# A change to a kernel

A Trainium2 kernel in raw Bass. Each change is traced through the code before it is run; then its result is given, and at the end why.

## The inputs

From the reference program:

~~~python
D_MODEL = 1024
BATCH = 1
SEQ = 256
DEPTH = 2
HEAD_DIM = 64
N_ATTN_HEADS = 8
N_KV_HEADS = 2
GQA_GROUP = N_ATTN_HEADS // N_KV_HEADS
ATTN_WIDTH = N_ATTN_HEADS * HEAD_DIM
KV_WIDTH = N_KV_HEADS * HEAD_DIM
ROPE_DIM = HEAD_DIM // 4
ROPE_THETA = 500000.0
DILATED_PATTERNS = ((128, 1), (512, 4), (2048, 16))
ATTN_BLOCK = 128
SSM_HEAD_DIM = 64
SSM_HEADS = 16
SSM_INNER = SSM_HEADS * SSM_HEAD_DIM
SSM_GROUPS = 2
D_STATE = 128
CONV_WIDTH = 4
CHUNK = 128
CONV_CH = SSM_INNER + 2 * SSM_GROUPS * D_STATE
MIX_WIDTH = ATTN_WIDTH + SSM_INNER
Q_END = ATTN_WIDTH
K_END = Q_END + KV_WIDTH
V_END = K_END + KV_WIDTH
Z_END = V_END + SSM_INNER
XBC_END = Z_END + CONV_CH
IN_PROJ = XBC_END + SSM_HEADS
FFN_HIDDEN = ((8 * D_MODEL + 3 * 256 - 1) // (3 * 256)) * 256
EPS = 1e-5
DEPTH_2 = 4
N_HEADS = D_MODEL // HEAD_DIM
D_FF = 2816
NORM_EPS = 1e-6
N_MIXERS = 3
REL_BUCKETS = 32
REL_MAX_DIST = 1024
QBLK = 128
A_KV_HEADS = 2
A_WINDOW = 128
B_KV_GROUPS = 4
CMP_LEN = 32
def setup_inputs(seed=0):
    out = dict(first_inputs(seed))
    for name, value in second_inputs(seed + 1).items():
        if name != "x":
            out[name + "_2"] = value
    return out
def setup_inputs(seed=0):
    import zlib
    import numpy as np
    out = dict(_drawn_inputs(seed))
    spreads = {}
    factors = {}
    for name, (base, spread) in spreads.items():
        noise = np.random.default_rng([zlib.crc32(name.encode()), seed]).standard_normal(out[name].shape)
        drawn = base * np.exp(spread * noise) if base else spread * noise
        out[name] = __import__('jax').numpy.asarray(drawn.astype(out[name].dtype))
    for name, factor in factors.items():
        out[name] = (out[name] * factor).astype(out[name].dtype)
    return out
~~~

## The kernel

This version passes the check below. Parts that the changes do not touch are left out, as marked.

~~~python
import math
from contextlib import ExitStack
import numpy as np
import concourse.bass as bass
from concourse import mybir
F32 = mybir.dt.float32
F32R = mybir.dt.float32r
I32 = mybir.dt.int32
ALU = mybir.AluOpType
ACT = mybir.ActivationFunctionType
AX_X = mybir.AxisListType.X
P = 128
SEQ = 256
NT = SEQ // P
D = 1024
KT = D // P
# ... lines 17 to 121 left out
def build_block(nc, T, out, stages):
    a = b = units = pairs = proj = gains = dups = outs = pre = post = 0
    for k, s in enumerate(stages):
        s.k = k
        s.a0, s.b0, s.unit0, s.pair0, s.proj0 = a, b, units, pairs, proj
        s.gain0, s.dup0, s.out0, s.pre, s.post = gains, dups, outs, pre, post
        outs += s.kind != "final"
        pre += s.kind != "final"
# ... lines 130 to 142 left out
    with ctx:
# ... lines 144 to 149 left out
        xT_hi, xT_lo = sb("xT_hi", [P, KT, SEQ], F32R), sb("xT_lo", [P, KT, SEQ], F32R)
# ... lines 151 to 246 left out
        acc = ctx.enter_context(nc.psum_tensor("acc", [P, 4, 512], F32))
# ... lines 248 to 261 left out
        turned, turn_hi, turn_lo = sem("turned"), sem("turn_hi"), sem("turn_lo")
# ... lines 263 to 327 left out
        def hi_slot_a(act, n, width=256, par=None):
# ... lines 329 to 332 left out
            nc.scalar.activation(a_view(hi_a, par)[:, :, 0:width], a_view(raw_a, par)[:, :, 0:width],
                                 ACT.Copy).then_inc(a_hi, 1)
# ... lines 335 to 339 left out
            par = n % 2 if par is None else par
            dve.wait_ge(a_hi, n + 1)
            nc.vector.tensor_tensor(a_view(lo_a, par)[:, :, 0:width], a_view(raw_a, par)[:, :, 0:width],
                                    a_view(hi_a, par)[:, :, 0:width].bitcast(F32), ALU.subtract).then_inc(a_lo, 1)
        def hi_slot_b(act, m, par):
            act.wait_ge(b_full[par], fills(m, par, 16))
            if not isinstance(m, int) or m >= 2:
                act.wait_ge(b_used, m - 1)
            nc.scalar.activation(hi_b[:, par, :], raw_b[:, par, :], ACT.Copy).then_inc(b_hi, 1)
        def lo_slot_b(dve, m, par):
            dve.wait_ge(b_hi, m + 1)
            nc.vector.tensor_tensor(lo_b[:, par, :], raw_b[:, par, :], hi_b[:, par, :].bitcast(F32),
                                    ALU.subtract).then_inc(b_lo, 1)
        def ahead_a(split, eng, n):
            s, i = stage_slot(n)
            if s is not None:
                split(eng, n, 256 if s.kind == "ffn" else slot_words(s, i))
        turn_bank = acc[:, :, :].rearrange("p (t h) (k c) -> p t h k c", t=NT, k=4)
        turn_others = [gu[:, 0, :], gu[:, 1, :], tp[:, 0, :], tp[:, 1, :]]
        def turn_y_pe(pe, L):
            for tt in range(NT):
                pe.wait_ge(yn_ready, 2 * L + tt + 1)
                for kt in range(KT):
                    mm = nc.tensor.transpose(turn_others[kt // 2][:, (kt % 2) * 256 + tt * P:(kt % 2) * 256 + (tt + 1) * P],
                                             y[:, tt, kt * P:(kt + 1) * P], ident)
                    if tt and kt % 2:
                        mm.then_inc(yturned, 1)
        def turn_y_act(act, L, col):
            for q in range(4):
                act.wait_ge(yturned, 4 * L + q + 1)
                for e in range(2):
                    kt = 2 * q + e
                    ins = nc.scalar.activation(oT_hi[:, 4 + kt, :], turn_others[q][:, e * 256:(e + 1) * 256],
                                               ACT.Copy, scale=col(kt))
                ins.then_inc(yturn_hi, 1)
        def turn_y_dve(dve, L, col):
            for q in range(4):
                dve.wait_ge(yturn_hi, 4 * L + q + 1)
                for e in range(2):
                    kt = 2 * q + e
                    ins = nc.vector.scalar_tensor_tensor(oT_lo[:, 4 + kt, :], turn_others[q][:, e * 256:(e + 1) * 256],
                                                         col(kt), oT_hi[:, 4 + kt, :].bitcast(F32), ALU.mult, ALU.subtract)
                ins.then_inc(yturn_lo, 1)
        def col(k, r):
            return cols[:, k, r:r + 1]
        def pre_col(s):
            if s.kind == "hybrid":
                return lambda kt: col(1, 8 * s.layer + kt)
            if s.kind == "ffn" and s.block == 1:
                return lambda kt: col(1, 16 + 8 * s.layer + kt)
            which = 2 if s.kind != "ffn" else 4 * s.half
            r = (s.layer % 2) * 48 + which * 8
            return lambda kt: col(2 + s.layer // 2, r + kt)
        def eps_of(s):
            return EPS1 if s.kind == "hybrid" or (s.kind == "ffn" and s.block == 1) or s.kind == "final" else EPS2
        def post_gain(s):
            return T["norm_g_2"][s.layer, 3 if s.kind != "ffn" else 1 + 4 * s.half]
        def wait_x(eng, s, t, h):
            if s.k:
                eng.wait_ge(x_ready[t], 2 * (s.k - 1) + h + 1)
            elif t == 0 and h == 0:
                eng.wait_ge(loaded, 16 * LOADS)
                eng.wait_ge(setup_dve, 1)
        def keep_warm(n):
            for _ in range(n):
                nc.tensor.matmul(tp[:, 0, 0:P], ident, C("flip"), start=True, stop=True)
        def pre_pe(pe, s):
            for t in range(NT):
                for h in range(2):
                    wait_x(pe, s, t, h)
                    if s.k == 0 and t == 0 and h == 0:
                        pe.wait_ge(bias_row_ready, 1)
                    for kt in range(4 * h, 4 * h + 4):
                        mm = nc.tensor.transpose(turn_bank[:, t, h, kt % 4, :], x[:, t, kt * P:(kt + 1) * P], ident)
                    mm.then_inc(turned, 1)
        def pre_act(act, s):
            col = pre_col(s)
            for t in range(NT):
                for h in range(2):
                    act.wait_ge(turned, 4 * s.pre + 2 * t + h + 1)
# ... lines 420 to 428 stand in the diff
        def square_x(act, s, t):
            wait_x(act, s, t, 1)
            act.drain()
            nc.scalar.activation(junk, x[:, t, :], ACT.Square, scale=D ** -0.5, accum_out=ssx[:, t:t + 1]).then_inc(sq_act, 1)
        def by_t(v):
            return v.rearrange("p (t c) -> p t c", t=NT)
        def rows_act(act, s):
            act.wait_ge(rb_ps, s.pre + 1)
            nc.scalar.activation(rb, tp[:, 1, 0:256], ACT.Copy).then_inc(rb_ready, 1)
# ... lines 438 to 445 stand in the diff
            dve.wait_ge(rstdx_ready, 2 * s.pre + 2)
            if s.kind == "B":
                nc.vector.tensor_scalar(nrstdx, rstdx, -1.0, None, ALU.mult)
            for t in range(NT):
                ins = nc.vector.tensor_scalar(diag[:, t, :], ident, rstdx[:, t:t + 1], None, ALU.mult)
            ins.then_inc(diag_ready, 1)
            if s.kind == "ffn":
                lo_slot_b(dve, s.b0, 0)
            ahead_a(lo_slot_a, dve, s.a0 + 1)
        def rows_pe(pe, s):
            pe.wait_ge(diag_ready, s.pre + 1)
            for t in range(NT):
                mm = nc.tensor.matmul(tp[:, 1, t * P:(t + 1) * P], ones, diag[:, t, :], start=True, stop=True)
            mm.then_inc(rb_ps, 1)
        def added_norm(s):
            return not (s.kind == "hybrid" or (s.kind == "ffn" and s.block == 1))
        def wait_out(eng, s, t, c):
            if 2 * t + c < 3:
                eng.wait_ge(out_done, 3 * s.out0 + 2 * t + c + 1)
            elif s.kind == "ffn":
                eng.wait_ge(b_used, s.b0 + FT)
            else:
                eng.wait_ge(a_used, s.a0 + KINDS[s.kind][1])
        def post_act(act, s):
            if not added_norm(s):
                return
            scale = D ** -0.5 * (2 if s.kind == "ffn" else 1)
            for t in range(NT):
                for c in range(2):
                    wait_out(act, s, t, c)
                    nc.scalar.activation(junk[:, c * 512:(c + 1) * 512], acc[:, 2 * t + c, :], ACT.Square, scale=scale,
                                         accum_out=ssy[:, 2 * t + c:2 * t + c + 1]).then_inc(post_sq, 1)
                act.drain()
        def post_dve(dve, s):
            def half(v, t, c):
                return v[:, t, c * 512:(c + 1) * 512]
            if not added_norm(s):
                for t in range(NT):
                    for c in range(2):
                        wait_out(dve, s, t, c)
                        if s.kind == "ffn":
                            ins = nc.vector.scalar_tensor_tensor(half(x, t, c), acc[:, 2 * t + c, :], rstdx[:, t:t + 1], half(x, t, c),
                                                                 ALU.mult, ALU.add)
                        else:
                            ins = nc.vector.tensor_tensor(half(x, t, c), acc[:, 2 * t + c, :], half(x, t, c), ALU.add)
                        ins.then_inc(x_ready[t], 1)
                return
            e = 4 * s.post
            dve.wait_ge(gain_full, 16 * (s.gain0 + 1))
            for t in range(NT):
                dve.wait_ge(post_sq, e + 2 * t + 1)
                nc.vector.tensor_tensor(half(xn, t, 0), acc[:, 2 * t, :], gain_b[:, 0:512], ALU.mult)
                dve.wait_ge(post_sq, e + 2 * t + 2)
                nc.vector.tensor_tensor(half(xn, t, 1), acc[:, 2 * t + 1, :], gain_b[:, 512:1024], ALU.mult)
                dve.wait_ge(rstdy_ready, 2 * s.post + t + 1)
                dve.drain()
                for c in range(2):
                    nc.vector.scalar_tensor_tensor(half(x, t, c), half(xn, t, c), rstdy[:, t:t + 1], half(x, t, c),
                                                   ALU.mult, ALU.add).then_inc(x_ready[t], 1)
# ... lines 505 to 515 stand in the diff
                                                  start=(part == 0 and e == 0 and kt == 0), stop=(part == 2 and e == 1 and kt == KT - 1))
            return mm
        def ffn_in_pe(pe, s, n, m, pa, pm, first=False):
            pe.wait_ge(a_hi, n + 1)
            if not isinstance(m, int) or m >= 2:
                pe.wait_ge(hid_ready, m - 1)
            w_hi, w_lo = a_view(hi_a, pa), a_view(lo_a, pa)
# ... lines 523 to 528 stand in the diff
                for kt in range(KT):
                    w = w_hi[:, kt, e * P:(e + 1) * P]
                    nc.tensor.matmul(o, w, xT_hi[:, kt, :], start=(kt == 0), stop=False)
                    nc.tensor.matmul(o, w, xT_lo[:, kt, :], start=False, stop=False)
                if e == 0:
                    pe.wait_ge(a_lo, n + 1)
                for kt in range(KT):
                    mm = nc.tensor.matmul(o, w_lo[:, kt, e * P:(e + 1) * P], xT_hi[:, kt, :], start=False, stop=(kt == KT - 1))
            mm.then_inc(a_used, 1)
        def down_pe(lhs_hi, lhs_lo, w_hi, w_lo, start, stop):
            for t in range(NT):
                for c in range(2):
                    for i, (l, w) in enumerate(((lhs_hi, w_hi), (lhs_hi, w_lo), (lhs_lo, w_hi))):
                        mm = nc.tensor.matmul(acc[:, 2 * t + c, :], l[:, t * P:(t + 1) * P], w[:, c * 512:(c + 1) * 512],
                                              start=(start and i == 0), stop=(stop and i == 2))
                    if stop and 2 * t + c < 3:
                        mm.then_inc(out_done, 1)
            return mm
        def ffn_out_pe(pe, m, pm, start=False, stop=False):
            pe.wait_ge(hid_lo, m + 1)
            pe.wait_ge(b_lo, m + 1)
            down_pe(h_hi[:, pm, :], h_lo[:, pm, :], hi_b[:, pm, :], lo_b[:, pm, :], start, stop).then_inc(b_used, 1)
        def ffn_pe(pe, s):
            pre_pe(pe, s)
            ffn_in_pe(pe, s, s.a0, s.b0, s.a0 % 2, 0, first=True)
            ffn_in_pe(pe, s, s.a0 + 1, s.b0 + 1, (s.a0 + 1) % 2, 1)
            ffn_out_pe(pe, s.b0, 0, start=True)
            with pe.Fori(1, FT // 2 - 1) as i:
                for e in range(2):
                    ffn_in_pe(pe, s, 2 * i + (s.a0 + e), 2 * i + (s.b0 + e), (s.a0 + e) % 2, e)
                    ffn_out_pe(pe, 2 * i + (s.b0 + e - 1), 1 - e)
            ffn_in_pe(pe, s, s.a0 + FT - 2, s.b0 + FT - 2, s.a0 % 2, 0)
            ffn_out_pe(pe, s.b0 + FT - 3, 1)
            ffn_in_pe(pe, s, s.a0 + FT - 1, s.b0 + FT - 1, (s.a0 + 1) % 2, 1)
            ffn_last_pe(pe, s)
        def ffn_last_pe(pe, s):
            def bank_pe(pm, t, c, stop):
                w = slice(c * 512, (c + 1) * 512)
                for i, (l, r) in enumerate(((h_hi, hi_b), (h_hi, lo_b), (h_lo, hi_b))):
                    mm = nc.tensor.matmul(acc[:, 2 * t + c, :], l[:, pm, t * P:(t + 1) * P], r[:, pm, w],
                                          start=False, stop=(stop and i == 2))
                return mm
            m = s.b0 + FT - 2
            pe.wait_ge(hid_lo, m + 1)
            pe.wait_ge(b_lo, m + 1)
            for t, c in ((0, 0), (0, 1), (1, 0)):
                bank_pe(0, t, c, False)
            pe.wait_ge(hid_lo, m + 2)
            pe.wait_ge(b_lo, m + 2)
            for c in range(2):
                bank_pe(1, 0, c, True).then_inc(out_done, 1)
            bank_pe(0, 1, 1, False).then_inc(b_used, 1)
            bank_pe(1, 1, 0, True).then_inc(out_done, 1)
            bank_pe(1, 1, 1, True).then_inc(b_used, 1)
        def ffn_tile_act(act, n, m, pa, pm, more_a, more_b):
            act.wait_ge(hid_scaled, m + 1)
            if not isinstance(m, int) or m >= 2:
                act.wait_ge(hid_ready, m - 1)
            nc.scalar.activation(sg[:, pm, :], gs[:, pm, :], ACT.Silu).then_inc(hid_gate, 1)
            act.wait_ge(hid_ready, m + 1)
            if not isinstance(m, int) or m >= 2:
                act.wait_ge(b_used, m - 1)
            nc.scalar.activation(h_hi[:, pm, :], hh32[:, pm, :], ACT.Copy).then_inc(hid_hi, 1)
            if more_a:
                hi_slot_a(act, n + 2, par=pa)
            if more_b:
                hi_slot_b(act, m + 1, 1 - pm)
        def ffn_tile_dve(dve, n, m, pa, pm, more_a, more_b):
            dve.wait_ge(a_used, n + 1)
            nc.vector.tensor_tensor(gs[:, pm, :], gu[:, pm, 0:256], rb, ALU.mult).then_inc(hid_scaled, 1)
            dve.wait_ge(hid_gate, m + 1)
            if not isinstance(m, int) or m >= 2:
                dve.wait_ge(hid_lo, m - 1)
                dve.wait_ge(hid_hi, m - 1)
            nc.vector.tensor_tensor(hh32[:, pm, :], sg[:, pm, :], gu[:, pm, 256:512], ALU.mult).then_inc(hid_ready, 1)
            dve.wait_ge(hid_hi, m + 1)
            nc.vector.tensor_tensor(h_lo[:, pm, :], hh32[:, pm, :], h_hi[:, pm, :].bitcast(F32), ALU.subtract)\
                .then_inc(hid_lo, 1)
            if more_a and more_b:
                lo_slot_a(dve, n + 2, par=pa)
            if more_b:
                lo_slot_b(dve, m + 1, 1 - pm)
        def ffn_tiles(eng, s, tile):
            def pair(i, more_a, end):
                for e in range(2):
                    tile(eng, 2 * i + (s.a0 + e), 2 * i + (s.b0 + e), (s.a0 + e) % 2, e, more_a, not (end and e))
            pair(0, True, False)
            with eng.Fori(1, FT // 2 - 1) as i:
                pair(i, True, False)
            pair(FT // 2 - 1, s.a0 + FT < A_TOTAL, True)
        def ffn_act(act, s):
            pre_act(act, s)
            hi_slot_b(act, s.b0, 0)
            rows_act(act, s)
            ffn_tiles(act, s, ffn_tile_act)
            post_act(act, s)
        def ffn_dve(dve, s):
            pre_dve(dve, s)
            dve.wait_ge(rb_ready, s.pre + 1)
            ffn_tiles(dve, s, ffn_tile_dve)
            post_dve(dve, s)
        def ffn_sync(sp, s):
            if s.block == 1:
                gate, up, down = T["w_gate"][s.layer], T["w_up"][s.layer], T["w_down"][s.layer]
                up0 = 0
            else:
                gate = up = T["ffn_w_in_2"][s.layer, s.half]
                down, up0 = T["ffn_w_out_2"][s.layer, s.half], FF
            gate = gate.rearrange("(k p) n -> p k n", p=P)
            up = up.rearrange("(k p) n -> p k n", p=P)
            def tile(n, m, j, pa, pm):
                dst = a_view(raw_a, pa)
                if not isinstance(n, int) or n >= 2:
                    sp.wait_ge(a_lo, n - 1)
                sp.dma_start(dst[:, :, 0:P], gate[:, :, bass.ds(j * P, P)]).then_inc(a_full[pa], 16)
                sp.dma_start(dst[:, :, P:2 * P], up[:, :, bass.ds(j * P + up0, P)]).then_inc(a_full[pa], 16)
                if not isinstance(m, int) or m >= 2:
                    sp.wait_ge(b_lo, m - 1)
                sp.dma_start(raw_b[:, pm, :], down[bass.ds(j * P, P), :]).then_inc(b_full[pm], 16)
            for e in range(2):
                tile(s.a0 + e, s.b0 + e, e, (s.a0 + e) % 2, e)
            with sp.Fori(1, FT // 2) as i:
                for e in range(2):
                    tile(2 * i + (s.a0 + e), 2 * i + (s.b0 + e), 2 * i + e, (s.a0 + e) % 2, e)
            if s.block == 2:
                load_gain(sp, s, post_gain(s))
        def load_gain(sp, s, row):
            for t in range(NT):
                sp.wait_ge(x_ready[t], 2 * (s.k - 1 if s.kind == "final" else s.k))
            sp.dma_start(gain_b, row.partition_broadcast(P)).then_inc(gain_full, 16)
        def mixer_sync(sp, s):
            if s.kind == "B":
                for m in range(2):
                    for c in (0, HD):
                        sp.dma_start(w2dup[:, m, :, c:c + HD], T["b_cmp_w2_2"][0, m].rearrange("(e p) d -> p e d", p=P))\
                            .then_inc(w2_full, 16)
            for i in range(KINDS[s.kind][1]):
                n = s.a0 + i
                if n >= 2:
                    sp.wait_ge(a_lo, n - 1)
                for k0, width, src in slot_sources(s, i):
                    sp.dma_start(a_view(raw_a, n)[:, k0:k0 + 4, 0:width], src).then_inc(a_full[n % 2], 16)
            if s.kind != "hybrid":
                load_gain(sp, s, post_gain(s))
        def proj_modes(s):
            return {"hybrid": [{"q": "f", "kv": "m", "xbc": "f"}.get(kind, "t") for kind, _ in HY_SLOTS], "A": "fmfff",
                    "B": "ffff" + "ff" + "f" + "t" + "f" + "t" + "t", "C": "fft" * 4}[s.kind]
        def proj_pe(pe, s, i):
            n, p, mode, width = s.a0 + i, s.proj0 + i, proj_modes(s)[i], slot_words(s, i)
            bank = gu[:, p % 2, :]
            w_hi, w_lo = a_view(hi_a, n), a_view(lo_a, n)
            jobs = []
            if mode == "f":
                jobs = [("f", e * 256, e * P, P) for e in range(2)]
            elif mode == "m":
                jobs = [("f", 0, 0, P)] + [("t", 256 + t * P, P, P, t) for t in range(NT)]
            else:
                jobs = [("t", t * 256, 0, width, t) for t in range(NT)]
            pe.wait_ge(a_lo, n + 1)
            if p >= 2:
# ... lines 689 to 694 stand in the diff
                for kt in range(KT):
                    wh, wl = w_hi[:, kt, c0:c0 + w], w_lo[:, kt, c0:c0 + w]
                    first, last = kt == 0, kt == KT - 1
                    if job[0] == "f":
                        o = bank[:, o0:o0 + 256]
                        nc.tensor.matmul(o, wh, xT_hi[:, kt, :], start=first, stop=False)
                        nc.tensor.matmul(o, wh, xT_lo[:, kt, :], start=False, stop=False)
                        mm = nc.tensor.matmul(o, wl, xT_hi[:, kt, :], start=False, stop=last)
                    else:
                        o, t = bank[:, o0:o0 + w], job[4]
                        xh, xl = xT_hi[:, kt, t * P:(t + 1) * P], xT_lo[:, kt, t * P:(t + 1) * P]
                        nc.tensor.matmul(o, xh, wh, start=first, stop=False)
                        nc.tensor.matmul(o, xh, wl, start=False, stop=False)
                        mm = nc.tensor.matmul(o, xl, wh, start=False, stop=last)
            mm.then_inc(a_used, 1)
        def proj_done(eng, p):
            eng.wait_ge(proj_out[p % 2], p // 2 + 1)
        def evacuate(eng, s, i, copy):
            n, p = s.a0 + i, s.proj0 + i
            eng.wait_ge(a_used, n + 1)
            copy(gu[:, p % 2, :]).then_inc(proj_out[p % 2], 1)
        def scaled(out, bank, rows=slice(0, P)):
            n = out.shape[1]
            return nc.vector.tensor_tensor(out, bank.rearrange("p (u t) -> p u t", u=n),
                                           rb[rows, :].unsqueeze(1).broadcast_to([out.shape[0], n, SEQ]), ALU.mult)
        def by_token(out, bank, func=ACT.Copy, factor=None):
            for t in range(NT):
                ins = nc.scalar.activation(out[:, t, :], bank[:, t, :], func, scale=(rstdx if factor is None else factor)[:, t:t + 1])
            return ins
        def out_pe(pe, s, slots):
            n_out = OUT_SLOTS[s.kind]
            first = s.a0 + KINDS[s.kind][1] - n_out
            for r in slots:
                n = first + r
                if s.kind == "hybrid" and r >= 2:
                    pe.wait_ge(yturn_lo, 4 * s.layer + r - 1)
                else:
                    pe.wait_ge(o_lo, s.pair0 + 2 * r + 2)
                pe.wait_ge(a_lo, n + 1)
                if r == n_out - 1:
                    last_out_pe(s, n, r).then_inc(a_used, 1)
                    continue
                for e in range(2):
                    k = 2 * r + e
                    mm = down_pe(oT_hi[:, k, :], oT_lo[:, k, :], hi_a[:, n % 2, e * D:(e + 1) * D],
                                 lo_a[:, n % 2, e * D:(e + 1) * D], k == 0, False)
                mm.then_inc(a_used, 1)
        def last_out_pe(s, n, r):
            for t in range(NT):
                for c in range(2):
                    for e in range(2):
                        k = 2 * r + e
                        l_hi, l_lo = oT_hi[:, k, t * P:(t + 1) * P], oT_lo[:, k, t * P:(t + 1) * P]
                        w = slice(e * D + c * 512, e * D + (c + 1) * 512)
                        w_hi, w_lo = hi_a[:, n % 2, w], lo_a[:, n % 2, w]
                        for i, (l, w) in enumerate(((l_hi, w_hi), (l_hi, w_lo), (l_lo, w_hi))):
                            mm = nc.tensor.matmul(acc[:, 2 * t + c, :], l, w, start=False, stop=(e == 1 and i == 2))
                    if 2 * t + c < 3:
                        mm.then_inc(out_done, 1)
            return mm
        def out_split(split, eng, s, slots=None):
            n_out = OUT_SLOTS[s.kind]
            first = s.a0 + KINDS[s.kind][1] - n_out
            for r in slots or range(0 if s.kind == "hybrid" else 2, n_out):
                if split is lo_slot_a and r == n_out - 1:
                    continue
                ahead_a(split, eng, first + r + 2)
        def unit(s, w):
            if s.kind == "hybrid":
                g = 2 * w // (H1 // KV1)
                return w, 0, kT1[:, g, :], (v1, g * HD, g * HD), C("dilated").unsqueeze(1).broadcast_to([P, 2, 384])
            if s.kind == "A":
                g = 2 * w // 8
                return w, 0, kT2[:, g, :], (v2, g * HD, g * HD), bias[:, 2 * w:2 * w + 2, :]
            if s.kind == "B":
                u, br = w // 2, w % 2
                g = 2 * u // 4
                return u, br, kT2[:, 4 * br + g, :], (v2b, 256 * br + g * HD, 256 * br + g * HD), bias[:, 2 * u:2 * u + 2, :]
            return w, 0, kT2[:, w, :], (v2, 2 * w * HD, (2 * w + 1) * HD), bias[:, 2 * w:2 * w + 2, :]
        def branches(s):
# ... lines 775 to 857 left out
        def attention_act(act, s, steps):
            W, nb = n_units(s), branches(s)
            for k in steps:
                if 0 <= k - 2 < W:
                    g = s.unit0 + k - 2
                    act.wait_ge(pt_ready, 2 * split_units(s, k - 2) - 1)
                    nc.scalar.activation(probT[:, g % 2, 0:512], gu[:, 0, :], ACT.Copy).then_inc(pt_act, 1)
# ... lines 865 to 878 left out
                if 0 <= k - 2 < W and (k - 2) % nb == nb - 1:
# ... lines 880 to 882 left out
                    nc.scalar.activation(oT_hi[:, u, :], tp[:, o % 2, 0:256], ACT.Copy).then_inc(o_hi, 1)
# ... lines 884 to 1067 left out
        def woven_proj_pe(pe, s, i):
# ... lines 1069 to 1073 left out
            for e in range(2):
                o, half = bank[:, e * 256:e * 256 + width], slice(e * P, (e + 1) * P)
                for kt in range(KT):
# ... lines 1077 to 1079 left out
                    if mode == "f":
                        wh, wl = w_hi[:, kt, half], w_lo[:, kt, half]
                        nc.tensor.matmul(o, wh, xT_hi[:, kt, :], start=first, stop=False)
                        nc.tensor.matmul(o, wh, xT_lo[:, kt, :], start=False, stop=False)
                        mm = nc.tensor.matmul(o, wl, xT_hi[:, kt, :], start=False, stop=last)
                    else:
                        xh, xl = xT_hi[:, kt, half], xT_lo[:, kt, half]
# ... lines 1087 to 1154 left out
        def turned_act(act, s, w):
            g = s.unit0 + w
            act.wait_ge(pt_whole, woven_units(s, w))
            nc.scalar.activation(probT[:, g % 2, :], turn_flat, ACT.Copy).then_inc(pt_act, 1)
        def values_act(act, s, w):
            act.wait_ge(o_ready, s.pair0 + w + 1)
            nc.scalar.activation(oT_hi[:, w, :], tp[:, 1, 256:512], ACT.Copy).then_inc(o_hi, 1)
# ... lines 1162 to 1176 left out
        def ac_dve(dve, s):
# ... lines 1178 to 1180 left out
            dve.wait_ge(rb_ready, s.pre + 1)
# ... lines 1182 to 1288 left out
        def b_act(act, s):
            pre_act(act, s)
            rows_act(act, s)
            for i in range(11):
# ... lines 1293 to 1300 left out
                if i in (3, 5):
                    m = (i - 3) // 2
                    act.wait_ge(z_ready, m + 1)
                    nc.scalar.activation(oT_hi[:, 4 * m:4 * m + 4, :], zpos[m].rearrange("p (k t) -> p k t", k=4), ACT.Copy)\
# ... lines 1305 to 1316 left out
            nc.scalar.activation(hid2, acc[:, 0, 0:P], ACT.Copy).then_inc(hid_out, 1)
            act.wait_ge(cmp_kv, 1)
            for h in range(2):
                r = slice(64 * h, 64 * h + 64)
                ins = nc.scalar.activation(kcd[r, :, h, :], gu[r, 0, 0:64].rearrange("p (g n) -> p g n", g=BG), ACT.Copy)
            ins.then_inc(ckv_out, 1)
            act.wait_ge(cmp_kv, 2)
            nc.scalar.activation(vcb, gu[:, 1, 0:256].rearrange("p (g n) -> p g n", g=BG), ACT.Copy).then_inc(ckv_out, 1)
# ... lines 1325 to 1327 left out
            for q in range(2):
                act.wait_ge(cmp_pt, q + 1)
                nc.scalar.activation(pcT[:, 2 * q:2 * q + 2, :], tp[:, q, :].rearrange("p (g t) -> p g t", g=2),
                                     ACT.Copy).then_inc(cmp_pt_out, 1)
# ... lines 1332 to 1334 left out
        def b_dve(dve, s):
            pre_dve(dve, s)
            nc.vector.memset(kcd, 0.0)
            dve.wait_ge(rb_ready, s.pre + 1)
# ... lines 1339 to 1515 left out
        def hybrid_act(act, s):
# ... lines 1517 to 1519 left out
            for i in range(1, KINDS[s.kind][1]):
                for h in range(2):
# ... lines 1522 to 1549 left out
                    if p == 21:
                        act.wait_ge(bc_ps, L + 1)
                        nc.scalar.activation(btok, acc[:, 2, 0:256].rearrange("p (g n) -> p g n", g=2), ACT.Copy)
                        nc.scalar.activation(cbT, acc[:, 3, :].rearrange("p (c g l) -> p c g l", c=2, g=2), ACT.Copy).then_inc(bc_out, 1)
                        silu_act(act, s, 5)
                    if p == 25:
                        act.wait_ge(state_ps, L + 1)
                        nc.scalar.activation(st0, tp[:, :, :].rearrange("p g n -> p (g n)"), ACT.Copy).then_inc(state_out, 1)
# ... lines 1558 to 1573 left out
        def tap_act(act, s, i, r):
            proj_done(act, s.proj0 + i)
            for e in range(2):
                k = 2 * r + e
                ins = nc.scalar.activation(conv[:, k, :], upad[:, e, 3:259], ACT.Identity,
                                           bias=col(0, 96 + CT * s.layer + k), scale=col(0, 4 * CT * s.layer + 3 * CT + k))
# ... lines 1580 to 1595 left out
        def ssm_col(s):
            return lambda kt: col(1, 32 + 8 * s.layer + kt)
        def hybrid_dve(dve, s):
# ... lines 1599 to 1601 left out
            dve.wait_ge(rb_ready, s.pre + 1)
# ... lines 1603 to 1688 left out
        def taps_dve(dve, s, i):
            L = s.layer
            dve.wait_ge(tap3, 6 * L + (i - 4) % 6 + 1)
            for tap in range(3):
                for e in range(2):
                    k = 2 * i + e
                    ins = nc.vector.scalar_tensor_tensor(conv[:, k, :], upad[:, e, tap:tap + 256],
                                                         col(0, 4 * CT * L + CT * tap + k), conv[:, k, :],
# ... lines 1697 to 1771 left out
        def pre_pool(pool, s):
            for t in range(NT):
                pool.wait_ge(sq_act, 2 * s.pre + t + 1)
# ... lines 1775 to 1801 left out
        def final_act(act, s):
            for t in range(NT):
                wait_x(act, s, t, 1)
                act.drain()
                nc.scalar.activation(junk, x[:, t, :], ACT.Square, scale=D ** -0.5, accum_out=ssx[:, t:t + 1]).then_inc(final_sq, 1)
            for b in range(4, 8):
                act.wait_ge(flip_ready, b + 1)
                flip_out(lambda o, i: nc.scalar.activation(o, i, ACT.Copy), b).then_inc(flip_act, 1)
# ... lines 1810 to 1845 left out
        def setup_dve_(dve):
# ... lines 1847 to 1864 left out
            for part in two_pi:
                nc.vector.scalar_tensor_tensor(arg, turns_, -part, arg, ALU.mult, ALU.add)
# ... lines 1867 to 1946 left out
~~~

## The check

Each version is built for the chip and then run in the instruction-level simulator with its race detector on. The run must end, and the outputs must be finite and agree with the reference within bounds. A version can fail by a data race, a semaphore race, a deadlock, NaN or inf, wrong values, a read of memory that it has not written, or a refusal by the build. The simulator fills memory that was never written with NaN and refuses most reads of bytes that still belong to an earlier tile.

## Change 1, to the kernel above

~~~diff
--- before.py
+++ after.py
@@ -420,9 +420,9 @@
                     if t == 0 and h == 0 and s.k == 0:
                         wait_x(act, s, 0, 0)
                     for kt in range(4 * h, 4 * h + 4):
-                        ins = nc.scalar.activation(xT_hi[:, kt, t * P:(t + 1) * P], turn_bank[:, t, h, kt % 4, :],
-                                                   ACT.Copy, scale=col(kt))
-                    ins.then_inc(turn_hi, 1)
+                        nc.scalar.activation(xT_hi[:, kt, t * P:(t + 1) * P], turn_bank[:, t, h, kt % 4, :],
+                                             ACT.Copy, scale=col(kt)).then_inc(turn_hi, 1)
+            for t in range(NT):
                 square_x(act, s, t)
             if s.k and stages[s.k - 1].kind in ("A", "C", "hybrid"):
                 ahead_a(hi_slot_a, act, s.a0 + 1)
@@ -438,8 +438,8 @@
         def pre_dve(dve, s):
             col = pre_col(s)
             for h in range(2):
-                dve.wait_ge(turn_hi, 4 * s.pre + 2 + h + 1)
                 for kt in range(4 * h, 4 * h + 4):
+                    dve.wait_ge(turn_hi, 16 * s.pre + 8 + kt + 1)
                     ins = nc.vector.scalar_tensor_tensor(by_t(xT_lo[:, kt, :]), turn_bank[:, :, h, kt % 4, :],
                                                          col(kt), by_t(xT_hi[:, kt, :].bitcast(F32)), ALU.mult, ALU.subtract)
                 ins.then_inc(turn_lo, 1)
@@ -505,11 +505,11 @@
         def first_products(pe, s, bank, w_hi, w_lo):
             for part in range(3):
                 for q in range(2):
-                    if part == 2 and q == 1:
-                        rows_pe(pe, s)
-                    if part != 1:
-                        pe.wait_ge((turn_hi, None, turn_lo)[part], (4 * s.pre + 2 + q + 1, None, 2 * s.pre + q + 1)[part])
+                    if part == 2:
+                        pe.wait_ge(turn_lo, 2 * s.pre + q + 1)
                     for kt in range(4 * q, 4 * q + 4):
+                        if part == 0:
+                            pe.wait_ge(turn_hi, 16 * s.pre + 8 + kt + 1)
                         for e in range(2):
                             w = (w_lo if part == 1 else w_hi)[:, kt, e * P:(e + 1) * P]
                             mm = nc.tensor.matmul(bank[:, e * 256:(e + 1) * 256], w, (xT_lo if part == 2 else xT_hi)[:, kt, :],
@@ -523,6 +523,7 @@
             if first:
                 pe.wait_ge(a_lo, n + 1)
                 first_products(pe, s, gu[:, pm, :], w_hi, w_lo).then_inc(a_used, 1)
+                rows_pe(pe, s)
                 return
             for e in range(2):
                 o = gu[:, pm, e * 256:(e + 1) * 256]
@@ -689,6 +690,7 @@
                 proj_done(pe, p - 2)
             if i == 0:
                 first_products(pe, s, bank, w_hi, w_lo).then_inc(a_used, 1)
+                rows_pe(pe, s)
                 return
             for job in jobs:
                 o0, c0, w = job[1:4]
~~~

### Trace

1. The diff, hunk by hunk.
- `pre_act`: `turn_hi` is now incremented on every one of the 16 transposed copies, where it was once per (t, h). `square_x` moves into a second `for t` loop after all copies. Touches `xT_hi`, `acc` (as `turn_bank`), `junk`, `ssx`, `sq_act`.
- `pre_dve`: the wait moves inside the `kt` loop, to `16 * s.pre + 8 + kt + 1`. Touches `acc`, `xT_hi`, `xT_lo`, `turn_lo`.
- `first_products`: the `turn_hi` wait is per `kt` in part 0, and `rows_pe` is removed from inside. Touches `gu`, `xT_hi`, `xT_lo`.
- `ffn_in_pe`: `rows_pe` is called after `.then_inc(a_used, 1)`.
- `proj_pe`: the same for `i == 0`. Touches `diag`, `tp[:, 1, 0:256]`, `rb_ps`.

2. Does the new count of `turn_hi` match its waits? For `s.pre` = 0, ACT issues t=0, kt=0..7 (values 1 to 8), then t=1, kt=0..7 (values 9 to 16). The wait for kt=0 is 9, for kt=3 it is 12, for kt=7 it is 16. For `s.pre` = 1 the base is 16 and kt=0 waits for 25, which is t=1, kt=0 of the second stage. The increments come from one engine with strict FIFO, each attached to its copy, so value 8+kt+1 means both t halves of `xT_hi[:, kt, :]` are written. The count holds. Any waiter on `turn_hi` in the left-out lines cannot be judged here.

3. Does moving `square_x` make a cycle? The squares need `wait_x(act, s, t, 1)`, already implied by the transposes that ACT waited for through `turned`. For k=0, `wait_x(act, s, 0, 0)` still precedes everything. Pool then waits for `sq_act` at `2 * s.pre + t + 1`. DVE waits for `rstdx_ready` only after its two `turn_lo` increments, and those need only `turn_hi`. ACT reaches the squares without waiting on DVE, so the chain is linear. The two squares both write `junk`, but `act.drain()` stands before each one. `x` is next written in `post_dve`, behind DVE's own `rstdx_ready` wait of `2 * s.pre + 2`, so that write is ordered too.

4. Does the later `rows_pe` close a cycle? PE now runs part 0 (`turn_hi`), part 1, part 2 (`turn_lo` at 2·pre+1, then 2·pre+2), increments `a_used`, then waits for `diag_ready`. DVE produces `turn_lo` twice, then waits for `rstdx_ready`, then increments `diag_ready`; none of these waits for `rb_ps`. After that DVE runs `lo_slot_b`, which needs `b_hi`; in `ffn_act` the call `hi_slot_b(act, s.b0, 0)` stands before `rows_act`. `rows_act` waits for `rb_ps`, which PE gives after `diag_ready`. Nothing on the way waits for `rb_ready`. For the FFN, `dve.wait_ge(rb_ready, s.pre + 1)` comes after `pre_dve`, and only then does `ffn_tile_dve` read `rb`. The early `a_used` therefore cannot lead DVE to a stale `rb`. No cycle appears in printed lines.

5. Is the accumulation in `first_products` still sound? `start` is set only at part 0, e=0, kt=0, and it clears the bits of the whole `gu` bank. The first e=1 matmul then meets clear bits and overwrites, as the Trainium skill's PSUM page describes for two groups with one `first_mm`. `rows_pe` writes `tp[:, 1, ...]`, another bank, so its start flags touch nothing of `gu`. The sum is unchanged.

6. Are the operands shared by PE and ACT safe at the finer step? PE at kt=0 reads `xT_hi[:, 0, :]` while ACT writes `xT_hi[:, 1, 128:256]`. These are disjoint SBUF bytes, and each kt has its own wait. DVE reads `xT_hi[:, kt, :]` after the same count. Sound as to data. `xT_lo[:, kt, :]` is written after `turn_hi`, which follows `turned`, which PE increments after its matmuls of the earlier stage; PE matmuls complete in order, so no earlier reader is left.

7. Which PSUM banks do ACT and DVE now touch together? `acc` is `[P, 4, 512]` fp32, so each `acc[:, b, :]` is 2 KiB, one bank. `turn_bank = acc[:, :, :].rearrange("p (t h) (k c) -> p t h k c", t=NT, k=4)` puts (t, h) in bank 2t+h with four kt tiles of 128 columns each. ACT for t=1, h=0 reads bank 2 at kt=0,1,2,3. DVE for h=0 reads `turn_bank[:, :, h, kt % 4, :]`, that is banks 0 and 2.

8. Is there an order between them? Before the change DVE waited for `4 * s.pre + 2 + h + 1` = 3 at h=0, which came with the last copy out of bank 2. ACT then went on to bank 3 while DVE read banks 0 and 2. At h=1 the wait for 4 came after ACT's last copy out of bank 3. No bank had two readers.

9. After the change, by hand with pre=0: ACT's copy t=1, kt=0 raises `turn_hi` to 9. DVE's wait for 9 passes and its `scalar_tensor_tensor` reads bank 2, columns 0:128. ACT's next instruction reads `turn_bank[:, 1, 0, 1, :]`, bank 2, columns 128:256, all 128 partitions. ACT has nothing to wait for between the two copies: the wait on `turned` is per h. Nothing orders DVE kt=0 against ACT kt=1, 2 or 3. At h=1 the same holds in bank 3 for kt=4 against 5, 6, 7.

10. Does it matter when both only read, and at disjoint columns? The Trainium skill's PSUM page says that any two different engines in one bank × quadrant at once raise `PSUM_COLLISION`, ScalarE read with VectorE read included and whether or not the bytes are the same, with wrong data mostly returned to the readers. The rule it draws is to guard PSUM by bank × quadrant. The copies run back to back and DVE starts as soon as the first ends, so the overlap is the ordinary case and not a rare one.

11. Do the neighbours show that granularity? `turn_y_act` increments `yturn_hi` once per bank, after both `e` copies, and `turn_y_dve` waits for that. `post_dve` waits for `post_sq` of a bank before reading it. The new `turn_hi` steps are the only printed place where DVE enters a bank that ACT is still reading.

12. Weighing. The counts, the accumulation and the move of `rows_pe` and `square_x` hold in the printed lines. The fault is the unordered ACT and DVE access to banks 2 and 3 of `acc`, met in the first stage on every schedule. Data values would be correct if the detector ignored reads against reads; that is the remaining chance of a pass. The forecast is a bank conflict reported by the race detector in the first `pre_act` / `pre_dve`.

Verdict before the run: it fails with a data race (chance of passing: 24 in 100).

### Result

The version failed with a data race.

~~~text
PsumBankConflict: PSUM bank conflict (core 0): DVE READ(acc) and the earlier Activation READ(acc) both use PSUM bank 2, partitions 0-31, and nothing orders them: the earlier instruction is Activation instruction #17 and engine DVE is only synchronized with Activation instructions through #14.
Prior Instruction I-1505 : ACT Activation out=[dt.float32r@xT_hi_set+896:[[2048, 128], [1, 128]]] in=[dt.float32@acc_set+1408:[[2048, 128], [1, 128]], 0, dt.float32@cols_set+131:[[512, 128], [1, 1]], 0] func=ActivationFunctionType.Copy  update:S[turn_hi]++1
Current Instruction I-4196 : DVE TensorScalarPtr wait:S[turn_hi]>=9 out=[dt.float32r@xT_lo_set:[[2048, 128], [1, 256]]] in=[dt.float32@acc_set:[[2048, 128], [1024, 2], [1, 128]], dt.float32@cols_set+128:[[512, 128], [1, 1]], dt.float32@xT_hi_set:[[2048, 128], [1, 256]]] op0=AluOpType.mult reverse0=False op1=AluOpType.subtract reverse1=False apply_transpose=False is_tensor_scalar_addr=False is_scalar_tensor_tensor=True is_tensor_tensor_scan=False negate_second_output=False 
~~~

## Trying a fix

Step 9 found it. I-4196 waits for `turn_hi` at 9, the kt=0 copy (#14); I-1505 (#17) reads `acc_set+1408`, bank 2's kt=3 tile. DVE must wait for each bank's last copy, count 12 then 16; the PE waits guard only SBUF and can stay fine-grained.

~~~diff
--- before.py
+++ after.py
@@ -439,6 +439,6 @@
             col = pre_col(s)
             for h in range(2):
+                dve.wait_ge(turn_hi, 16 * s.pre + 8 + 4 * h + 4)
                 for kt in range(4 * h, 4 * h + 4):
-                    dve.wait_ge(turn_hi, 16 * s.pre + 8 + kt + 1)
                     ins = nc.vector.scalar_tensor_tensor(by_t(xT_lo[:, kt, :]), turn_bank[:, :, h, kt % 4, :],
                                                          col(kt), by_t(xT_hi[:, kt, :].bitcast(F32)), ALU.mult, ALU.subtract)
~~~

At 12, ACT has finished banks 0 and 2 and can only enter bank 3; at 16 it has finished banks 1 and 3, so no bank keeps two readers. Both counts are reached without DVE, so no cycle arises. PE keeps its per-kt waits. The remaining risk is a left-out waiter on `turn_hi`, or a left-out caller of `first_products` that now lacks `rows_pe`. A pass is likely. Chance of passing: 87 in 100.

The patched version passed the check.

The run confirms that bank-wide waits in `pre_dve` suffice in the simulator; the patched version was not run on a chip. The patch cures the fault: DVE enters a bank only after ACT's last copy from it. It gives up DVE's per-`kt` start, while PE's per-`kt` waits, the moved `square_x` and the later `rows_pe` stay. No run tested each of those three by itself. The printed lines show no other place to mend. Counts 12 and 16 are those of `s.pre` = 0.

## Why change 1 failed

Two engines may not use one PSUM bank and quadrant at once, reads against reads included, at disjoint columns too. The rule is in the message and on the PSUM page. Before the change the one increment after each (t, h) group kept it, because it came with ACT's last copy out of a bank.

A chip would be harmed if the reads overlap: the page reports `PSUM_COLLISION` and wrong data for ScalarE and VectorE reads (not run).

The trace in hindsight. The forecast was right, and by the true cause; steps 7 to 9 decided it. Step 10 answered from the PSUM page that two reads at disjoint columns matter on the chip. Step 12 still doubted whether the detector counts them, and the result shows that it does. Step 3's link from `sq_act` to `rstdx_ready` rests on `pre_pool` lines left out. Step 3 has ACT reach the squares without waiting on DVE, and the fix has both counts reached without DVE; this holds only within one stage. For `s.k` above 0, `wait_x` waits for `x_ready`, which DVE raises in the stage before, so there is still no cycle. The patched version keeps the moved `square_x`, the later `rows_pe` and the per-`kt` PE waits, so the simulator's check found no fault in them. The conflict at h=1 in bank 3 follows from the code, but no run showed it.

To carry over. When a semaphore is made finer so that a second engine starts sooner, check PSUM operands by bank and quadrant, not by bytes: no two of PE, ACT and DVE may use one bank and quadrant at the same time, two reads and disjoint columns included.
